# A change to a kernel

A Trainium2 kernel in raw Bass. Each change is traced through the code before it is run; then its result is given, and at the end why.

## The inputs

From the reference program:

~~~python
D_MODEL = 1024
BATCH = 1
SEQ = 256
DEPTH = 2
N_MEM = 256
HEAD_DIM = 64
ROPE_THETA = 500000.0
ROPE_FRACTION = 4
RMS_EPS = 1e-6
NEG_INF = -1e30
TINY = 1e-20
DSA_HEADS = 8
DSA_IDX_HEADS = 8
DSA_IDX_DIM = 32
DSA_TOPK = 256
DSA_QBLOCK = 128
MOBA_HEADS = 8
MOBA_BLOCK = 256
MOBA_TOPK = 3
MOBA_QBLOCK = 32
NSA_HEADS = 16
NSA_GROUPS = 4
NSA_CMP_LEN = 32
NSA_CMP_STRIDE = 16
NSA_SEL_LEN = 64
NSA_SEL_TOPK = 16
NSA_WINDOW = 512
NSA_QBLOCK = 32
NSA_FORCE = 1e4
MEM_HEADS = 4
MEM_HEAD_DIM = 128
D_FF = ((8 * D_MODEL + 3 * 256 - 1) // (3 * 256)) * 256
AB_SIZES = (DSA_HEADS * HEAD_DIM, HEAD_DIM, HEAD_DIM, DSA_IDX_HEADS * DSA_IDX_DIM, DSA_IDX_DIM, DSA_IDX_HEADS, MOBA_HEADS * HEAD_DIM, MOBA_HEADS * HEAD_DIM, MOBA_HEADS * HEAD_DIM)
AB_WIDTH = sum(AB_SIZES)
AB_MIX_WIDTH = (DSA_HEADS + MOBA_HEADS) * HEAD_DIM
C_SIZES = (NSA_HEADS * HEAD_DIM,) + (NSA_GROUPS * HEAD_DIM,) * 6 + (NSA_HEADS * 3,)
C_WIDTH = sum(C_SIZES)
C_MIX_WIDTH = NSA_HEADS * HEAD_DIM
def setup_inputs(seed=0):
    out = dict(first_inputs(seed))
    for name, value in second_inputs(seed + 1).items():
        if name != "x":
            out[name + "_2"] = value
    return out
def setup_inputs(seed=0):
    import zlib
    import numpy as np
    out = dict(_drawn_inputs(seed))
    spreads = {}
    factors = {'norm_mem': 8.0,
     'norm_mem_src': 8.0,
     'dsa_q_norm': 8.0,
     'dsa_k_norm': 8.0,
     'moba_q_norm': 8.0,
     'moba_k_norm': 6.549,
     'nsa_q_norm': 8.0,
     'nsa_kcmp_norm': 8.0,
     'nsa_ksel_norm': 8.0,
     'nsa_kwin_norm': 8.0,
     'nsa_cmp_pos_k': 8.0,
     'mem_q_norm': 8.0,
     'mem_k_norm': 8.0,
     'norm1_g_2': 3.481,
     'pool_scale_2': 8.0,
     'conv_b_2': 14.545,
     'rg_b_r_2': 44.74,
     'rg_b_i_2': 64.0,
     'norm2_g_2': 12.571,
     'router_group_b_2': 28.091,
     'router_expert_b_2': 44.747,
     'norm_f_g_2': 8.164}
    for name, (base, spread) in spreads.items():
        noise = np.random.default_rng([zlib.crc32(name.encode()), seed]).standard_normal(out[name].shape)
        drawn = base * np.exp(spread * noise) if base else spread * noise
        out[name] = jnp.asarray(drawn.astype(out[name].dtype))
    for name, factor in factors.items():
        out[name] = (out[name] * factor).astype(out[name].dtype)
    return out
~~~

## The kernel

This version passes the check below. Parts that the changes do not touch are left out, as marked.

~~~python
from contextlib import ExitStack
import math
import numpy as np
import concourse.bass as bass
from concourse import mybir
F32 = mybir.dt.float32
F32R = mybir.dt.float32r
I32 = mybir.dt.int32
ALU = mybir.AluOpType
ACT = mybir.ActivationFunctionType
AX = mybir.AxisListType.X
P = 128
T = 256
C = T // P
D = 1024
KC = D // P
DH = 64
FF = 2816
FB = 256
RING = 3
UNIT = 2048
# ... lines 22 to 49 left out
        self.unit, self.units, self.index = unit, -(-k // 4), index
# ... lines 51 to 53 left out
class Plan:
# ... lines 55 to 87 left out
        base = self.turns
# ... lines 89 to 105 left out
    def landed(self, u):
        e = self.experts_
        if u >= e.base:
            slot = e.raw_slot(u)
# ... lines 110 to 115 left out
        self.n, self.base, self.l, self.dmas = n, base, l, dmas
        self.first, self.last = 2, n - 1
class Experts:
    def __init__(self, base):
        self.base, self.end = base, base + 6 * N_RUN
# ... lines 121 to 123 left out
    def up(self, n):
# ... lines 125 to 130 left out
        self.n, self.per, self.first, self.outs, self.batch, self.banks = n, per, first, outs, batch, banks
# ... lines 132 to 135 left out
    def __init__(self, branches, scale, weight=None, first=None):
        self.branches, self.scale, self.weight, self.first = branches, scale, weight, first
        self.at = (0, branches[0].nk)
        self.width = branches[0].nk + branches[1].nk
def build(nc, a, out):
    ctx = ExitStack()
    with ctx:
# ... lines 143 to 147 left out
        def flag(name):
            if name not in flags:
                flags[name] = sem(name)
            return flags[name]
        raw = [sb(f"raw{i}", [P, UNIT]) for i in range(RING)]
        whi = [sb(f"whi{i}", [P, UNIT], F32R) for i in range(RING)]
        wlo = [sb(f"wlo{i}", [P, UNIT], F32R) for i in range(RING)]
        x = sb("x", [P, C, D])
        ahi, alo = sb("ahi", [P, KC, T], F32R), sb("alo", [P, KC, T], F32R)
        bhi, blo = sb("bhi", [P, KC, T], F32R), sb("blo", [P, KC, T], F32R)
# ... lines 158 to 178 left out
        row_scale, half_scale, half_scale2 = (sb(n, [P, C]) for n in ("row_scale", "half_scale", "half_scale2"))
# ... lines 180 to 186 left out
        silu = shared[:, 0:1024].rearrange("p (c a f) -> p c a f", c=C, a=2)
# ... lines 188 to 194 left out
        psum = [ctx.enter_context(nc.psum_tensor(f"bank{i}", [P, 512], F32)) for i in range(8)]
        G, TB, SCB = psum[0:4], psum[4:6], psum[6:8]
# ... lines 197 to 204 left out
        hi_done, lo_done, unit_used = (sem(n) for n in ("hi_done", "lo_done", "unit_used"))
# ... lines 206 to 211 left out
        ff_tanh, ff_silu, ff_turned, ff_hi, ff_lo = (sem(n) for n in ("ff_tanh", "ff_silu", "ff_turned", "ff_hi", "ff_lo"))
# ... lines 213 to 218 left out
        L = [{}, {}]
        M = [{}, {}]
        for l in range(2):
# ... lines 222 to 250 left out
            s["out"] = plan.product(a["ab_w_out" if l == 0 else "nsa_w_out"][0], D, evac="dve")
# ... lines 252 to 259 left out
            s["mo"] = plan.product(a["mem_w_o"][l], D, k=4, evac="dve")
            s["fturn"] = plan.turn(4, 1, 1)
            plan.turn_in_scores |= {s["fturn"] + 2, s["fturn"] + 3}
            s["ff"] = plan.blocks(FF // FB, 2, l)
            s["ff"].start = sum(b["ff"].n for b in L[:l])
# ... lines 265 to 272 left out
        N["pa"] = plan.product(a["proj_a_2"][0], D, k=4, evac="dve")
        N["pb"] = plan.product(a["proj_b_2"][0], D, evac="dve")
        N["oturn"] = plan.turn(4, 1, 1)
        N["out"] = plan.product(a["w_out_2"][0], D, evac="dve")
        N["h2turn"] = plan.turn(4, 1, 1)
        E = plan.experts()
        XN = zv(0, D)
# ... lines 280 to 283 left out
        MEMIN = feat[:, 0:2 * D].rearrange("p (c n) -> p c n", c=C)
# ... lines 285 to 295 left out
        GATE = z[:, 9088:9184].rearrange("p (c n) -> p c n", c=C)
# ... lines 297 to 304 left out
        POOLT = z[:, 4096:5120].rearrange("p (k t) -> p k t", t=T)
        IG = memo[:, 0:2048].rearrange("p (k t) -> p k t", t=T)
        GATEW = memo[:, 2048:4096].rearrange("p (a k n) -> p a k n", a=2, k=8)
        POOLW = shared[:, 1664:2176].rearrange("p (g n) -> p g n", g=4)
        SP4 = shared[:, 2176:2192]
        LAM = shared[:, 2192:2256].rearrange("p (a k) -> p a k", a=8)
# ... lines 311 to 316 stand in the diff
        YHI, YLO, PICK_T = AHI[:, 512:1536], ALO[:, 512:1536], AHI[:, 1536:1792]
        gate_tanh, hidden = shared[:, 0:512], shared[:, 512:1024]
        before_, ones, slot_ids = (z[:, P * i:P * i + P] for i in range(3))
        PICK = [z[:, 384 + 256 * i:640 + 256 * i].rearrange("p (c s) -> p c s", c=C) for i in range(2)]
        token_w = z[:, 904:914].rearrange("p (c n) -> p c n", c=C)
        gain_wide = z[:, 1024:2048]
# ... lines 323 to 328 left out
        def y_bank(g, n):
            return G[2 * (g % 2) + n]
        def rows_of(t_, g):
            return t_[:, :, P * (g % 2):P * (g % 2) + P]
        def bank_of(s, c):
            return G[2 * (s.index % 2) + c][:, 0:s.width]
        def turn_bank(n):
            return (SCB if n in plan.turn_in_scores else TB)[n % 2]
        def gain_of(g):
            return lambda k: cols[:, 0, 8 * g + k:8 * g + k + 1]
        def cmp_bank(c, half_):
            return (SCB if c == 0 else G[2 * ((L[1]["vg"][0].index + 1) % 2):])[half_]
# ... lines 341 to 359 left out
                 + [pair(Z0, AQ + P * i) for i in range(4)] + [pair(Z0, BQ + P * i) for i in range(4)]
                 + [pair(Z0, BK + P * i) for i in range(4)])
        JOBSQ = [pair(Z1, NQ + P * i) for i in range(8)]
        JOBSK = [pair(Z1, KSEL + P * i) for i in range(2)] + [pair(Z1, KWIN + P * i) for i in range(2)]
        JOBSC = [pair(Z1, KCMP + P * g) for g in range(4)]
        SQ1 = {name: feat[:, a_:a_ + C * n * DH].rearrange("p (c h d) -> p c h d", c=C, d=DH)
# ... lines 366 to 371 stand in the diff
            return G[2 * (1 - k // 4) + k % 2][DH * half_:DH * half_ + DH, T * (k // 2 % 2) + P * c:T * (k // 2 % 2) + P * c + P]
        def bank_chunks(k, apart):
            return slice(4 * (1 - k // 2) + k % 2, 4 * (1 - k // 2) + k % 2 + 3, 2) if apart else slice(2 * k, 2 * k + 2)
        def items0():
            out_ = []
            for q0, k0, one_key, bias, v0, dv, chunk in ((2048, 3072, False, causal, BV, DH, 4), (1024, 768, True, dsa_bias, AV, 0, 0)):
                for h in range(8):
                    r = slice(DH * (h % 2), DH * (h % 2) + DH)
# ... lines 380 to 388 left out
        def items1():
            out_ = []
            for h0 in (0, 2, 8, 10):
                for h, c in [(h0 + i + (4 + (i ^ 1) - i if second else 0), c) for i in range(2) for c in range(C) for second in range(2)]:
                    (jq, half_), g = place1(h), h // 4
                    r = slice(DH * half_, DH * half_ + DH)
# ... lines 395 to 402 left out
        def items_mem(l):
            return [Item([Branch(feat[:, T * h + P * c:T * h + P * (c + 1)], memk[l][:, h, :], T, zero[:, :],
                                 [memv[l][:, b, P * h:P * h + P] for b in range(C)],
                                 G[h // 2][:, T * (h % 2) + P * c:T * (h % 2) + P * c + P]) for c in range(C)], P ** -0.5)
# ... lines 407 to 419 left out
        def _(sp):
            def slot_free(u, static=True):
                if not static or u >= RING:
                    sp.wait_ge(lo_done, u - RING + 1)
            def load_expert(u, src):
                slot, m = E.raw_slot(u), u - E.base
                if m >= RING_E - RING:
                    sp.wait_ge(lo_done, u - RING_E + 1)
                sp.dma_start(RAW[slot].rearrange("p (k n) -> p k n", k=src.shape[1]), src).then_inc(raw_loaded[slot], 16)
            def load_experts():
# ... lines 430 to 432 left out
                def weights(name, n, k):
                    w = a[name][0].rearrange("(g i) r n -> g i r n", i=PER_GRP)
                    w = w[bass.ds(group, 1) if n >= N_EXP else slice(n // PER_GRP, n // PER_GRP + 1), n % PER_GRP]
# ... lines 436 to 454 left out
            def load_up(b, j, half, u, slot, static):
                slot_free(u, static)
                dst = raw[slot][:, :].rearrange("p (k a f) -> p k a f", k=4, a=2)
                for n in range(2):
                    src = a["ffn_w_in"][b.l, 512 * half:512 * half + 512, FF * n:FF * n + FF].rearrange("(k p) f -> p k f", p=P)
                    sp.dma_start(dst[:, :, n, :], src[:, :, bass.ds(j * FB, FB)]).then_inc(raw_loaded[slot], 16)
            def load_down(b, j, u, slot, static):
# ... lines 462 to 464 left out
                sp.dma_start(raw[slot][:, :].rearrange("p (r n) -> p r n", r=2), src).then_inc(raw_loaded[slot], 16)
# ... lines 466 to 480 left out
            def load(dst, src, name):
                sp.dma_start(dst, src).then_inc(flag(name), 16)
# ... lines 483 to 489 left out
            for n, s in enumerate(plan.loads):
# ... lines 491 to 508 left out
                if s is L[1]["keys"][0]:
                    sp.wait_ge(pved, L[0]["mheads"].outs + 4)
# ... lines 511 to 513 left out
                if s is N["in"][0]:
                    sp.wait_ge(pved, L[1]["mheads"].outs + 4)
# ... lines 516 to 522 left out
                if s is N["pb"][-1]:
                    sp.wait_ge(flag("lru_done"), 1)
                    sp.dma_start(gain_wide, a["norm2_g_2"].broadcast_to([P, D])).then_inc(flag("moe_gain_in"), 16)
# ... lines 526 to 530 left out
                    sp.dma_start(final_gain, a["norm_f_g_2"].rearrange("(a n) -> a n", a=1).broadcast_to([P, D])).then_inc(flag("final_gain_in"), 16)
# ... lines 532 to 536 left out
        def _(pool):
# ... lines 538 to 588 left out
            pool.wait_ge(slab_act, L[0]["in"][1].done_act)
            pool.wait_ge(slab_dve, L[0]["in"][1].done_dve)
# ... lines 591 to 616 left out
            for n, last in ((0, L[1]["q0turn"] + 2), (1, L[1]["q1turn2"] + 1)):
                pool.wait_ge(flag("q_plain1"), n + 1)
                pool.wait_ge(turned, last)
# ... lines 620 to 623 left out
            pool.wait_ge(pved, L[1]["mheads"].outs + 4)
# ... lines 625 to 651 left out
        def _(act):
            step = Chain(act, act_step)
            at = [0]
            def hi(u, slot, n, landed, static=True):
                act.wait_ge(raw_loaded[slot], landed)
                if not static or u >= RING:
                    act.wait_ge(unit_used, u - RING + 1)
                act.activation(whi[slot][:, 0:n], raw[slot][:, 0:n], ACT.Copy).then_inc(hi_done, 1)
# ... lines 660 to 664 left out
            def expert_hi(u):
                slot = plan.raw_slot(u)
                act.wait_ge(raw_loaded[slot], plan.landed(u))
                act.wait_ge(unit_used, u - RING + 1)
                act.activation(whi[u % RING][:, :], RAW[slot], ACT.Copy).then_inc(hi_done, 1)
            def product(slabs, dst, src=bank_of, scale=True, ahead=2):
                for s in slabs:
                    split_to(s.end + ahead)
                    if s.evac == "both":
                        act.wait_ge(unit_used, s.end)
                        act.activation(dst(s, 0), src(s, 0), ACT.Copy, scale=row_scale[:, 0:1] if scale is True else scale
                                       ).then_inc(slab_act, 1)
            def to_t(base, batches, gain, dst):
                for b in batches:
                    act.wait_ge(turned, base + b + 1)
                    bank = turn_bank(base + b)
                    for n in range(2):
                        k = 2 * b + n
                        ins = act.activation(dst[:, k, :], bank[:, T * n:T * n + T], ACT.Copy,
                                             scale=gain(k) if callable(gain) else gain)
                    ins.then_inc(turn_act, 1)
            def squares(src, tag, scratch=2048, first=0):
                for c in range(C):
                    ins = act.activation(z[:, scratch + D * c:scratch + D * c + D], src[:, c, :], ACT.Square,
                                         accum_out=sumsq[:, first + c:first + c + 1])
                ins.then_inc(flag("squared_" + tag), 1)
            def head_squares(parts, slabs, tag):
                act.wait_ge(slab_act, slabs[-1].done_act)
                act.wait_ge(slab_dve, slabs[-1].done_dve)
                for src, dst in parts:
                    ins = act.activation(dst, src, ACT.Square)
                ins.then_inc(flag("head_squares_" + tag), 1)
            def turn_copy(n, dst):
                act.wait_ge(turned, n + 1)
                act.activation(dst, turn_bank(n)[:, 0:dst.shape[1]], ACT.Copy).then_inc(turn_act, 1)
            def attention(items, run, banks, apart=False, between=None):
                n, per = run.n, run.per
                for t in range(0, n + 6, 2):
                    if t < n:
                        for i in (t, t + 1):
# ... lines 705 to 708 left out
                            for m in range(2):
                                a_, b_ = it.at[m], it.at[m] + it.branches[m].nk
                                ins = act.activation(run.prob[g % 4][:, a_:b_], run.masked[g % 2][:, a_:b_], ACT.Exp, scale=-1.0,
# ... lines 712 to 714 left out
                    if 0 <= t - 4 < n:
# ... lines 716 to 720 left out
                        act.activation(run.probt[1][:, 0:w], TB[(run.batch + i) % 2][:, 0:w], ACT.Copy).then_inc(turn_act, 1)
                    if between:
                        between(t)
                    if t >= 6 and (t - 4) % per == 0:
                        k = banks[(t - 4) // per - 1]
                        act.wait_ge(pved, run.outs + t - 4)
                        act.activation(ahi[:, bank_chunks(k, apart), :], G[k][:, :].rearrange("p (k t) -> p k t", k=2),
                                       ACT.Copy).then_inc(heads_hi, 1)
            def mem_attention(run, banks):
                for t in range(8):
                    if t < 4:
                        g = run.first + t
                        act.wait_ge(item_masked, g + 1)
                        for m in range(2):
                            ins = act.activation(run.prob[t][:, T * m:T * m + T], SCB[g % 2][:, T * m:T * m + T], ACT.Exp,
                                                 scale=mem_q_scale[:, m, t:t + 1], bias=mem_bias[:, t, m:m + 1],
# ... lines 737 to 739 left out
                    if 0 <= i < 4 and i % 2:
                        act.wait_ge(turned, run.batch + i + 1)
                        if i >= 2:
                            act.wait_ge(pved, run.outs + i - 1)
                        act.activation(run.probt[1], TB[(run.batch + i) % 2][:, :], ACT.Copy).then_inc(turn_act, 1)
                    if t >= 5 and t % 2:
                        k = banks[(t - 5) // 2]
# ... lines 747 to 786 stand in the diff
                    act.wait_ge(gathered, 2 * g + b + 1)
                    act.activation(rows_of(bhi, g)[:, 4 * b:4 * b + 4, :], y_bank(g, b)[:, :].rearrange("p (k s) -> p k s", k=4),
                                   ACT.Copy).then_inc(rows_hi, 1)
            def slot_weights(g):
                act.wait_ge(weights_gathered, g + 1)
                act.activation(SLOT_W[g % 2], SCB[1][:, 0:5], ACT.Copy).then_inc(weights_out, 1)
            def picks(g):
                act.wait_ge(picks_turned, g + 1)
                act.activation(PICK_T, SCB[1][:, 256:512], ACT.Copy).then_inc(picks_out, 1)
            def group_out(g):
                act.wait_ge(unit_used, E.down(PER_GRP * g + 3) + 2)
                for n in range(2):
                    act.activation(YHI[:, 512 * n:512 * n + 512], y_bank(g, n)[:, :], ACT.Copy).then_inc(y_hi, 1)
            def expert_tanh(n):
                act.wait_ge(unit_used, E.up(n) + 2)
# ... lines 802 to 804 left out
                act.activation(gate_tanh, TB[0][:, :], ACT.Tanh, scale=SLOT_W[n // PER_GRP % 2][:, 0:1]).then_inc(x_tanh, 1)
            def expert_hidden(n):
                act.wait_ge(x_turned, n + 1)
                act.activation(XFH, SCB[0][:, :].rearrange("p (r s) -> p r s", r=4), ACT.Copy).then_inc(x_hi, 1)
            def experts():
                for n in range(N_RUN + 1):
                    g, i = n // PER_GRP, n % PER_GRP
                    if n < N_RUN:
                        u = E.up(n)
# ... lines 814 to 840 left out
            def load(dst, src, name):
                act.dma_start(dst, src).then_inc(flag(name), 16)
# ... lines 843 to 847 left out
            for part in range(2):
                to_t(L[0]["hturn"], range(2 * part, 2 * part + 2), gain_of(G_MIX[0]), ahi)
# ... lines 850 to 853 left out
            for l in range(2):
# ... lines 855 to 861 left out
                if l == 0:
# ... lines 863 to 891 left out
                    for n in (1, 2):
                        for v in range(2):
                            split_to(kv[n].unit + v + RING)
                            for i in range(8 * n - 8 + 4 * v, 8 * n - 4 + 4 * v):
# ... lines 896 to 899 left out
                                act.activation(relu_out[g % 3][:, 0:nk], SCB[g % 2][:, 0:nk], ACT.Relu).then_inc(exped, 1)
# ... lines 901 to 909 left out
                else:
# ... lines 911 to 919 left out
                    act.activation(HIT, HID, ACT.Tanh, scale=0.5).then_inc(flag("cmp_tanh"), 1)
# ... lines 921 to 938 left out
                    act.activation(GATE, Z1[:, :, GT:C_W], ACT.Tanh, scale=0.5).then_inc(flag("gates_tanh"), 1)
# ... lines 940 to 963 left out
                for n in range(2):
                    product(s["mq"][n:n + 1], lambda s_, c: ZM[:, c, s_.c0:s_.c0 + 256], scale=1.0)
                    head_squares([(heads(ZM, 256 * n, 2, P), heads(zv(2048, 512), 256 * n, 2, P))], s["mq"][n:n + 1], f"memq{l}")
                    if n == 0:
                        for b in range(2):
                            act.wait_ge(turned, M[l]["kturn"] + 2)
                            act.activation(memo[:, 2048 * l + 512 * b:2048 * l + 512 * b + 512],
                                           TB[(M[l]["kturn"] + b) % 2][:, :], ACT.Copy).then_inc(turn_act, 1)
# ... lines 972 to 977 left out
                act.wait_ge(slab_dve, s["mo"][-1].done_dve)
# ... lines 979 to 998 left out
            for k in range(8):
# ... lines 1000 to 1004 left out
                act.activation(IG[:, k, :], bank[:, T:2 * T], ACT.Tanh, scale=0.5, bias=HB[:, 1, k:k + 1]).then_inc(turn_act, 1)
# ... lines 1006 to 1008 left out
            act.activation(ULT, RG, ACT.Exp, scale=-1.0).then_inc(flag("decay"), 1)
            act.wait_ge(flag("decay"), 1)
            act.activation(RG, RG, ACT.Tanh).then_inc(flag("decay_tanh"), 1)
# ... lines 1012 to 1014 left out
            act.activation(ZG, ZG, ACT.Tanh, scale=0.5).then_inc(flag("mix_gates"), 1)
            to_t(N["yturn"], range(2), lambda k: cols[:, 1, R_PS + k:R_PS + k + 1], ahi)
            act.wait_ge(flag("drive_squared"), 1)
            act.activation(RG, RG, ACT.Sqrt, scale=0.25).then_inc(flag("drive_scale"), 1)
            act.wait_ge(flag("lru_out"), 1)
            act.activation(bhi[:, :, :], ULT, ACT.Copy).then_inc(flag("lru_hi"), 1)
# ... lines 1021 to 1026 left out
            act.activation(rhi[:, :, :], route_w, ACT.Copy).then_inc(flag("router_hi"), 1)
# ... lines 1028 to 1034 left out
            act.activation(LOGITS_T, SCB[1][0:20, 0:T], ACT.Copy).then_inc(flag("logits_out"), 1)
# ... lines 1036 to 1046 left out
        def _(dve):
# ... lines 1048 to 1061 left out
            def product(slabs, dst, src=bank_of, scale=True, ahead=2):
                for s in slabs:
                    split_to(s.end + ahead)
                    dve.wait_ge(unit_used, s.end)
                    if s.evac == "both":
                        if scale is None:
                            dve.tensor_copy(dst(s, 1), src(s, 1)).then_inc(slab_dve, 1)
# ... lines 1069 to 1108 left out
            def row_scales(tag):
# ... lines 1110 to 1118 left out
                else:
                    dve.sem_inc(flag("row_scale_" + tag), 1)
# ... lines 1121 to 1132 left out
            def turns(base, n, dst):
                for b in range(n):
                    dve.wait_ge(turned, base + b + 1)
                    dve.tensor_copy(dst(b), turn_bank(base + b)[:, :]).then_inc(turn_dve, 1)
# ... lines 1137 to 1159 left out
            def head_scales(sq, n, tag, first, more=0):
# ... lines 1161 to 1163 left out
                dve.sem_inc(flag("head_scales"), 1)
            def attention(items, run, banks, apart=False, between=None, ahead=None):
                n, per = run.n, run.per
                for t in range(0, n + 6, 2):
                    for i in (t, t + 1):
# ... lines 1169 to 1176 left out
                        if i < n:
                            it, g = items[i], run.first + i
                            dve.wait_ge(scored, g + 1)
                            for m, b_ in enumerate(it.branches):
                                s_ = slice(it.at[m], it.at[m] + b_.nk)
                                ins = dve.tensor_tensor_reduce(run.masked[g % 2][:, s_], SCB[g % 2][:, s_], b_.bias, -it.scale,
# ... lines 1183 to 1186 left out
                    if 0 <= t - 4 < n:
# ... lines 1188 to 1192 left out
                        dve.tensor_copy(run.probt[0][:, 0:w], TB[(run.batch + i) % 2][:, 0:w]).then_inc(turn_dve, 1)
                    if between:
                        between(t)
                        between(t + 1)
                    if t >= 6 and (t - 4) % per == 0:
# ... lines 1198 to 1200 left out
                        dve.tensor_tensor(alo[:, bank_chunks(k, apart), :], G[k][:, :].rearrange("p (k t) -> p k t", k=2),
                                          ahi[:, bank_chunks(k, apart), :].bitcast(F32), ALU.subtract).then_inc(heads_lo, 1)
            def mem_q_norm(l, n):
# ... lines 1204 to 1208 left out
                step(dve.tensor_tensor(mem_q_scale[:, :, 2 * n:2 * n + 2], s_y[:, 0:2 * C].rearrange("p (c h) -> p c h", c=C),
                                       half_scale[:, :].unsqueeze(2).broadcast_to([P, C, 2]), ALU.mult))
            def mem_attention(l, run, second_turn, banks, first_out):
                for t in range(8):
                    if t < 4:
                        g = run.first + t
                        dve.wait_ge(scored, g + 1)
                        step(dve.tensor_reduce(mem_max[:, t, :], SCB[g % 2][:, :].rearrange("p (c n) -> p c n", c=C), AX, ALU.max))
# ... lines 1217 to 1230 left out
                    if 0 <= i < 4 and i % 2 == 0:
# ... lines 1232 to 1234 left out
                        dve.tensor_copy(run.probt[0], TB[(run.batch + i) % 2][:, :]).then_inc(turn_dve, 1)
                    if t >= 5 and t % 2:
                        k = banks[(t - 5) // 2]
                        dve.wait_ge(heads_hi, run.banks + (t - 5) // 2 + 1)
                        dve.tensor_tensor(alo[:, 2 * k:2 * k + 2, :], G[k][:, :].rearrange("p (k t) -> p k t", k=2),
                                          ahi[:, 2 * k:2 * k + 2, :].bitcast(F32), ALU.subtract).then_inc(heads_lo, 1)
            def ff_silu_(b, j, static=True):
                n = b.start + j
                for c in range(C):
# ... lines 1244 to 1258 stand in the diff
                ff_silu_(b, 0)
                split_to(b.base + 4)
                ff_hidden(b, 0)
                split_to(b.base + 6)
                ff_silu_(b, 1)
                split_to(b.base + 7)
                with dve.Fori(b.first, b.last) as j:
                    ff_hidden(b, j - 1)
                    for c in (1, 2):
                        lo(b.base + 3 * j + c, (b.base + c) % RING, UNIT)
                    ff_silu_(b, j, False)
                    lo(b.base + 3 * j + 3, (b.base + 3) % RING, UNIT)
                at[0] = b.base + 3 * b.last + 1
                for j in range(b.last, b.n):
                    ff_hidden(b, j - 1)
# ... lines 1274 to 1284 stand in the diff
                    ins.then_inc(flag(f"ff_added{l}"), 1)
            def pick_slots(g):
                if g >= 2:
                    dve.wait_ge(picks_turned, g - 1)
                for c in range(C):
                    if g < N_GRP:
# ... lines 1291 to 1295 left out
            def group_rows(g, banks=range(2)):
                for b in banks:
                    dve.wait_ge(rows_hi, 2 * g + b + 1)
                    dve.tensor_tensor(rows_of(blo, g)[:, 4 * b:4 * b + 4, :], y_bank(g, b)[:, :].rearrange("p (k s) -> p k s", k=4),
                                      rows_of(bhi, g)[:, 4 * b:4 * b + 4, :].bitcast(F32), ALU.subtract).then_inc(rows_lo, 1)
# ... lines 1301 to 1309 left out
            def expert_half(n):
# ... lines 1311 to 1313 left out
                dve.scalar_tensor_tensor(out=hidden, in0=gate_tanh, scalar=1.0, in1=TB[0][:, :], op0=ALU.add,
                                         op1=ALU.mult).then_inc(x_half, 1)
            def expert_silu(n):
                dve.wait_ge(unit_used, E.up(n) + 4)
                dve.wait_ge(x_half, n + 1)
                w = 1 + n % PER_GRP
                dve.scalar_tensor_tensor(out=hidden, in0=hidden, scalar=SLOT_W[n // PER_GRP % 2][:, w:w + 1], in1=TB[1][:, :],
                                         op0=ALU.mult, op1=ALU.mult).then_inc(x_silu, 1)
            def expert_hidden(n):
                dve.wait_ge(x_hi, n + 1)
                dve.tensor_tensor(XFL, SCB[0][:, :].rearrange("p (r s) -> p r s", r=4), XFH.bitcast(F32),
                                  ALU.subtract).then_inc(x_lo, 1)
            def experts():
                for n in range(N_RUN + 1):
                    g, i = n // PER_GRP, n % PER_GRP
                    if n < N_RUN:
                        u = E.up(n)
# ... lines 1331 to 1373 left out
            dve.tensor_copy(cols[:, 1, 0:68], SCB[0][:, 256:324]).then_inc(flag("cols_ready"), 1)
# ... lines 1375 to 1396 left out
            for l in range(2):
# ... lines 1398 to 1470 left out
                else:
# ... lines 1472 to 1474 left out
                    dve.sem_inc(flag("keys_normed"), 1)
# ... lines 1476 to 1493 left out
                    dve.tensor_copy(KCN[:, 0, :], SCB[1][:, 0:DH]).then_inc(flag("cmp_k_read"), 1)
# ... lines 1495 to 1498 left out
                    dve.sem_inc(flag("q_plain1"), 1)
# ... lines 1500 to 1504 left out
                    dve.sem_inc(flag("q_plain1"), 1)
# ... lines 1506 to 1526 left out
                    def compressed_prob(c):
# ... lines 1528 to 1531 left out
                        gate = GATE[:, c, :].rearrange("p (h b) -> p h b", b=3)[:, :, 0]
# ... lines 1533 to 1554 left out
                dve.sem_inc(flag("mem_k_normed"), 1)
# ... lines 1556 to 1648 left out
            dve.tensor_tensor(blo[:, :, :], ULT, bhi[:, :, :].bitcast(F32), ALU.subtract).then_inc(flag("lru_done"), 1)
# ... lines 1650 to 1693 left out
            dve.sem_inc(flag("group_hot"), 1)
# ... lines 1695 to 1748 left out
        def _(pe):
            def mm3(dst, lhi, llo, rhi_, rlo_, start, stop):
                pe.matmul(dst, lhi, rhi_, start=start, stop=False)
                pe.matmul(dst, lhi, rlo_, start=False, stop=False)
                return pe.matmul(dst, llo, rhi_, start=False, stop=stop)
            def unit_ready(u):
                pe.wait_ge(lo_done, u + 1)
            def product(slabs, lhi, llo, between=None, left=None, ready=None):
                group = 0
                for s in slabs:
# ... lines 1759 to 1762 left out
                    for i in range(s.units):
# ... lines 1764 to 1770 left out
                        for c in range(C):
# ... lines 1772 to 1774 left out
                            for k in range(nk):
                                kk = 4 * s.order[i] + k
                                ins = mm3(bank_of(s, c), lhi[:, kk, P * c:P * c + P], llo[:, kk, P * c:P * c + P],
                                          wh[:, k, :], wl[:, k, :], i + k == 0, 4 * i + k == s.k - 1)
                        ins.then_inc(unit_used, 1)
# ... lines 1780 to 1814 left out
            def attention(items, run, between=None):
                n = run.n
                for t in range(0, n + 6, 2):
                    if t < n:
# ... lines 1819 to 1821 left out
                        for m in range(2):
                            for i in (t, t + 1):
                                it = items[i]
                                b_ = it.branches[m]
                                ins = pe.matmul(SCB[(run.first + i) % 2][:, it.at[m]:it.at[m] + b_.nk], b_.q, b_.k, start=True, stop=True)
                                if m == 1:
                                    ins.then_inc(scored, 1)
                    if between:
                        between(t)
# ... lines 1831 to 1854 left out
            def mem_attention(items, run, s_):
                for t in range(8):
                    if t < 4:
# ... lines 1858 to 1861 left out
                        for m, b_ in enumerate(it.branches):
                            ins = pe.matmul(SCB[g % 2][:, it.at[m]:it.at[m] + b_.nk], b_.q, b_.k, start=True, stop=True)
# ... lines 1864 to 1877 left out
                        emptied(run.batch + i + 1)
                        for m, b_ in enumerate(items[i].branches):
                            for b, v in enumerate(b_.v):
                                a_ = T * m + P * b
                                ins = pe.matmul(b_.out, v, run.probt[i % 2][:, a_:a_ + P], start=b == 0, stop=b == C - 1)
                        ins.then_inc(pved, 1)
# ... lines 1884 to 1902 stand in the diff
            def ff_turn(b, j, static=True):
                n = b.start + j
                pe.wait_ge(ff_silu, n + 1)
                if not static or n >= 1:
                    pe.wait_ge(ff_lo, n)
                for f in range(2):
# ... lines 1909 to 1928 stand in the diff
                    ff_turn(b, j - 1, False)
                    ff_up(b, j, False)
                    ff_down(b, j - 1, s, u=b.base + 3 * j + 1)
# ... lines 1932 to 1940 stand in the diff
            pe.wait_ge(flag("rows_in"), 16 * 16)
            pe.transpose(SCB[0][:, 0:C], pos_r[:, :], ident[0:C, 0:C])
            pe.transpose(SCB[0][:, 128:208], rows[:, 0, :], ident[0:80, 0:80])
            pe.transpose(SCB[0][:, 256:324], rows[0:68, 1, :], ident[0:68, 0:68]).then_inc(flag("positions_turned"), 1)
            for l in range(2):
                s = L[l]
                if l == 0:
# ... lines 1948 to 1955 left out
                    product(s["in"], ahi, alo, left=s["hturn"], between=in_between)
                    product(M[0]["kv"][0:1], bhi, blo, left=mem_turn[0], between=second_mem)
# ... lines 1958 to 1963 left out
                    def two_logits(group):
                        for i in range(index_item[0], index_item[0] + 2):
                            c, h, g = i // 8, i % 8, s["index"] + i
                            r = slice(32 * (h % 4), 32 * (h % 4) + 32)
                            if i >= 2:
                                pe.wait_ge(exped, g - 1)
                            pe.matmul(SCB[g % 2][:, 0:P * (c + 1)], feat[r, T * (h // 4) + P * c:T * (h // 4) + P * c + P],
# ... lines 1971 to 1973 left out
                    product(M[0]["kv"][1:2], bhi, blo, two_logits)
                    pe.wait_ge(flag("qk_ready0"), 3)
                    turns(s["qturn"] + 6, JOBS0[12:16], drain=False)
                    product(M[1]["kv"][0:1], ahi, alo, two_logits, left=mem_turn[1])
                    product(M[1]["kv"][1:2], ahi, alo)
# ... lines 1979 to 1983 left out
                    attention(items0(), s["heads"], between=banks_free)
                else:
                    half_t(s["hturn"], 0, xsrc, flag("ff_added0"), 1)
                    def keys_between(group):
# ... lines 1988 to 1993 left out
                        if group == 13:
                            emptied(s["posturn"] + 1)
                            pe.wait_ge(flag("cmp_weights_in"), 32)
                            for j in range(CMP_LEN):
                                for n in range(2):
                                    r = slice(DH * n, DH * n + DH)
                                    ins = pe.matmul(SCB[n][0:DH, 0:75].rearrange("p (g n) -> p g n", g=5), CMPW[r, j, :],
                                                    KCVT[r, :, j:j + CMP_STRIDE * (N_CMP - 1) + 1:CMP_STRIDE], start=j == 0, stop=j == CMP_LEN - 1)
                            ins.then_inc(flag("cmp_w1_done"), 1)
                    def q1_between(group):
                        if group == 0:
                            pe.wait_ge(flag("cmp_silu"), 1)
                            pe.matmul(SCB[1][:, 0:DH], HIT[:, 0, :, :].rearrange("p g n -> p (g n)"), w2[:, 0, :],
# ... lines 2007 to 2052 left out
                product(s["out"], ahi, alo, ready=lambda i: pe.wait_ge(heads_lo, s["heads"].banks + 2 * i + 2),
                        between=lambda group:
# ... lines 2055 to 2120 left out
            pe.matmul(SCB[0][:, 128:256], ones, before_, start=True, stop=True).then_inc(flag("slot_ids"), 1)
# ... lines 2122 to 2131 left out
            def rank_tokens():
# ... lines 2133 to 2138 left out
                pe.matmul(TB[0][:, 8:12], ones, ghot[:, 1, :], start=False, stop=True).then_inc(flag("ranked"), 1)
# ... lines 2140 to 2177 left out
            def expert_up(n, bank, u):
                g = n // PER_GRP
                for h in range(2):
# ... lines 2181 to 2183 left out
                    slot = (u + h) % RING
                    for k in range(4):
                        kk = 4 * h + k
                        ins = mm3(bank[:, :], rows_of(bhi, g)[:, kk, :], rows_of(blo, g)[:, kk, :],
                                  whi[slot][:, 512 * k:512 * k + 512], wlo[slot][:, 512 * k:512 * k + 512], kk == 0, kk == KC - 1)
                    ins.then_inc(unit_used, 1)
# ... lines 2190 to 2196 left out
            def expert_down(n):
                g, u = n // PER_GRP, E.down(n)
                pe.wait_ge(x_lo, n + 1)
                for h in range(2):
                    unit_ready(u + h)
                    slot = (u + h) % RING
# ... lines 2203 to 2208 left out
                    ins.then_inc(unit_used, 1)
# ... lines 2210 to 2259 left out
~~~

## The check

Each version is built for the chip and then run in the instruction-level simulator with its race detector on. The run must end, and the outputs must be finite and agree with the reference within bounds. A version can fail by a data race, a semaphore race, a deadlock, NaN or inf, wrong values, a read of memory that it has not written, or a refusal by the build. The simulator fills memory that was never written with NaN and refuses most reads of bytes that still belong to an earlier tile.

## Change 1, to the kernel above

~~~diff
--- before.py
+++ after.py
@@ -311,6 +311,7 @@
         HB = shared[:, 2256:2272].rearrange("p (a k) -> p a k", a=2)
         GELU = [z[:, a_:a_ + 1024].rearrange("p (k t) -> p k t", t=T) for a_ in (6144, 8192)]
         FHI, FLO = ahi[:, 0:2, :], alo[:, 0:2, :]
+        LAST_HI, LAST_LO = ahi[:, 2:4, :], alo[:, 2:4, :]
         RAW = [r[:, :] for r in raw] + [memo[:, 0:UNIT], memo[:, UNIT:2 * UNIT], feat[:, 1024:1024 + UNIT], feat[:, 3072:3072 + UNIT]]
         AHI, ALO = (t_[:, :, :].rearrange("p k t -> p (k t)") for t_ in (ahi, alo))
         XFH, XFL = (t_[:, 0:512].rearrange("p (r s) -> p r s", r=4) for t_ in (AHI, ALO))
@@ -366,6 +367,8 @@
                for name, a_, n in (("q0", 2048, 8), ("q1", 3072, 8), ("sel", 4096, 4), ("win", 4608, 4))}
         ROPET1 = feat[:, 4608:5120]
         JOBSM = [pair(ZM, P * i) for i in range(4)]
+        def up_bank(b, j, c):
+            return G[2 * (L[b.l]["mo"][0].index % 2) + c] if isinstance(j, int) and j == 0 else TB[c]
         def head_out(k, half_, c):
             return G[k // 2][DH * half_:DH * half_ + DH, T * (k % 2) + P * c:T * (k % 2) + P * c + P]
         def head_out1(k, half_, c):
@@ -747,40 +750,40 @@
                         act.wait_ge(pved, run.outs + t - 3)
                         act.activation(ahi[:, 2 * k:2 * k + 2, :], G[k][:, :].rearrange("p (k t) -> p k t", k=2),
                                        ACT.Copy).then_inc(heads_hi, 1)
-            def ff_up_out(j, static=True):
+            def ff_up_out(b, j, static=True):
                 for c in range(C):
                     if c == 0:
                         act.wait_ge(unit_used, ff_gu_unit(j))
                         if not static or ff_n(j) >= 1:
                             act.wait_ge(ff_silu, ff_n(j))
-                    act.activation(silu[:, c, 0, :], TB[c][:, 0:FB], ACT.Tanh, scale=half_scale[:, c:c + 1]).then_inc(ff_tanh, 1)
-            def ff_hidden(j):
+                    act.activation(silu[:, c, 0, :], up_bank(b, j, c)[:, 0:FB], ACT.Tanh, scale=half_scale[:, c:c + 1]).then_inc(ff_tanh, 1)
+            def ff_hidden(j, dst=FHI):
                 act.wait_ge(ff_turned, ff_n(j) + 1)
-                act.activation(FHI, SCB[0][:, :].rearrange("p (f t) -> p f t", f=2), ACT.Copy).then_inc(ff_hi, 1)
+                act.activation(dst, SCB[0][:, :].rearrange("p (f t) -> p f t", f=2), ACT.Copy).then_inc(ff_hi, 1)
             def blocks(b):
                 nonlocal ff_n, ff_gu_unit
                 ff_n = lambda j: b.start + j
                 ff_gu_unit = lambda j: b.base + 2 if isinstance(j, int) and j == 0 else b.base + 3 * j + 1
                 split_to(b.base + 3)
-                ff_up_out(0)
+                ff_up_out(b, 0)
                 split_to(b.base + 4)
                 ff_hidden(0)
                 split_to(b.base + 6)
-                ff_up_out(1)
+                ff_up_out(b, 1)
                 split_to(b.base + 7)
                 with act.Fori(b.first, b.last) as j:
                     ff_hidden(j - 1)
                     for c in (1, 2):
                         hi(b.base + 3 * j + c, (b.base + c) % RING, UNIT, landed_at(b, j, c), False)
-                    ff_up_out(j, False)
+                    ff_up_out(b, j, False)
                     hi(b.base + 3 * j + 3, (b.base + 3) % RING, UNIT, landed_at(b, j, 3), False)
                 at[0] = b.base + 3 * b.last + 1
                 for j in range(b.last, b.n):
                     ff_hidden(j - 1)
                     split_to(b.base + min(3 * j + 3, 3 * b.n))
-                    ff_up_out(j)
+                    ff_up_out(b, j)
                     split_to(b.base + min(3 * j + 4, 3 * b.n))
-                ff_hidden(b.n - 1)
+                ff_hidden(b.n - 1, LAST_HI)
             ff_n = ff_gu_unit = None
             def group_rows(g, banks=range(2)):
                 for b in banks:
@@ -1244,15 +1247,15 @@
                     dve.wait_ge(ff_tanh, 2 * n + c + 1)
                     if c == 0 and (not static or n >= 1):
                         dve.wait_ge(ff_turned, n)
-                    gate, up, t1 = TB[c][:, 0:FB], TB[c][:, FB:2 * FB], silu[:, c, 1, :]
+                    gate, up, t1 = up_bank(b, j, c)[:, 0:FB], up_bank(b, j, c)[:, FB:2 * FB], silu[:, c, 1, :]
                     dve.scalar_tensor_tensor(out=t1, in0=silu[:, c, 0, :], scalar=1.0, in1=gate, op0=ALU.add,
                                              op1=ALU.mult).then_inc(flag("silu_half"), 1)
                     dve.wait_ge(flag("silu_half"), 2 * n + c + 1)
                     ins = dve.scalar_tensor_tensor(out=t1, in0=t1, scalar=half_scale2[:, c:c + 1], in1=up, op0=ALU.mult, op1=ALU.mult)
                 ins.then_inc(ff_silu, 1)
-            def ff_hidden(b, j):
+            def ff_hidden(b, j, hi_=FHI, dst=FLO):
                 dve.wait_ge(ff_hi, b.start + j + 1)
-                dve.tensor_tensor(FLO, SCB[0][:, :].rearrange("p (f t) -> p f t", f=2), FHI.bitcast(F32),
+                dve.tensor_tensor(dst, SCB[0][:, :].rearrange("p (f t) -> p f t", f=2), hi_.bitcast(F32),
                                   ALU.subtract).then_inc(ff_lo, 1)
             def blocks(b):
                 split_to(b.base + 3)
@@ -1274,11 +1277,11 @@
                     split_to(b.base + min(3 * j + 3, 3 * b.n))
                     ff_silu_(b, j)
                     split_to(b.base + min(3 * j + 4, 3 * b.n))
-                ff_hidden(b, b.n - 1)
+                ff_hidden(b, b.n - 1, LAST_HI, LAST_LO)
             def add_blocks(b, l):
                 split_to(b.base + 3 * b.n + 2)
-                dve.wait_ge(unit_used, b.base + 3 * b.n)
                 for n in range(2):
+                    dve.wait_ge(flag(f"ff_summed{l}"), n + 1)
                     for c in range(C):
                         xs = x[:, c, 512 * n:512 * n + 512]
                         ins = dve.tensor_tensor(xs, xs, G[2 * c + n][:, :], ALU.add)
@@ -1884,19 +1887,21 @@
             def ff_up(b, j, static=True, between=None):
                 u0 = b.base + 3 * j - (0 if isinstance(j, int) and j == 0 else 1)
                 s0 = b.base % RING if isinstance(j, int) and j == 0 else (b.base - 1) % RING
-                if not static or b.start + j >= 1:
+                if not static or (b.start + j >= 1 and j != 1):
                     pe.wait_ge(ff_silu, b.start + j)
                 for half_ in range(2):
                     unit_ready(u0 + half_)
                     if between and half_:
                         emptied(b.left + 4)
+                    if static and j == 1 and half_:
+                        ff_turn(b, 0)
                     slot = (s0 + half_) % RING
                     for c in range(C):
                         if between and half_ == 0 and c == 1:
                             between()
                         for k in range(4):
                             kk = 4 * half_ + k
-                            ins = mm3(TB[c][:, :], bhi[:, kk, P * c:P * c + P], blo[:, kk, P * c:P * c + P],
+                            ins = mm3(up_bank(b, j, c)[:, :], bhi[:, kk, P * c:P * c + P], blo[:, kk, P * c:P * c + P],
                                       whi[slot][:, 512 * k:512 * k + 512], wlo[slot][:, 512 * k:512 * k + 512],
                                       kk == 0, kk == KC - 1)
                     ins.then_inc(unit_used, 1)
@@ -1909,20 +1914,32 @@
                     for c in range(C):
                         ins = pe.transpose(SCB[0][:, T * f + P * c:T * f + P * c + P], silu[:, c, 1, P * f:P * f + P], ident[:, :])
                 ins.then_inc(ff_turned, 1)
-            def ff_down(b, j, slot, first=False, last=False, u=None):
+            def ff_down(b, j, slot, first=False, u=None, between=None):
                 pe.wait_ge(ff_lo, b.start + j + 1)
                 unit_ready(u)
                 for c in range(C):
+                    if between and c:
+                        between()
                     for f in range(2):
                         for n in range(2):
                             w = slice(D * f + 512 * n, D * f + 512 * n + 512)
                             ins = mm3(G[2 * c + n][:, :], ahi[:, f, P * c:P * c + P], alo[:, f, P * c:P * c + P],
-                                      whi[slot][:, w], wlo[slot][:, w], first and f == 0, last and f == 1)
+                                      whi[slot][:, w], wlo[slot][:, w], first and f == 0, False)
                 ins.then_inc(unit_used, 1)
+            def ff_down_last(b, slot, u):
+                pe.wait_ge(ff_lo, b.start + b.n)
+                unit_ready(u)
+                for n in range(2):
+                    for c in range(C):
+                        for f in range(2):
+                            w = slice(D * f + 512 * n, D * f + 512 * n + 512)
+                            ins = mm3(G[2 * c + n][:, :], LAST_HI[:, f, P * c:P * c + P], LAST_LO[:, f, P * c:P * c + P],
+                                      whi[slot][:, w], wlo[slot][:, w], False, f == 1)
+                    ins.then_inc(flag(f"ff_summed{b.l}"), 1)
+                pe.sem_inc(unit_used, 1)
             def blocks(b, between=None):
                 s = (b.base + 1) % RING
                 ff_up(b, 0, between=between)
-                ff_turn(b, 0)
                 ff_up(b, 1)
                 ff_down(b, 0, s, first=True, u=b.base + 4)
                 with pe.Fori(b.first, b.last) as j:
@@ -1932,9 +1949,8 @@
                 for j in range(b.last, b.n):
                     ff_turn(b, j - 1)
                     ff_up(b, j)
-                    ff_down(b, j - 1, s, u=b.base + 3 * j + 1)
-                ff_turn(b, b.n - 1)
-                ff_down(b, b.n - 1, (b.base + 3 * b.n - 1) % RING, last=True, u=b.base + 3 * b.n - 1)
+                    ff_down(b, j - 1, s, u=b.base + 3 * j + 1, between=(lambda: ff_turn(b, b.n - 1)) if j == b.n - 1 else None)
+                ff_down_last(b, (b.base + 3 * b.n - 1) % RING, b.base + 3 * b.n - 1)
             pe.wait_ge(flag("masks_ready"), 1)
             half_t(L[0]["hturn"], 0, xsrc, flag("x_in"), 16)
             pe.wait_ge(flag("positions_float"), 1)
~~~

### Trace

1. The hunks in order.
   - `LAST_HI, LAST_LO`: chunks 2:4 of `ahi`/`alo`.
   - `up_bank`: block 0's up product goes to the G pair of `L[l]["mo"][0]`; other blocks stay in TB.
   - ACT: `ff_up_out` takes `b` and reads `up_bank`; `ff_hidden` takes a destination; the last call uses `LAST_HI`.
   - DVE: silu reads `up_bank`; the last `ff_hidden` uses `LAST_HI`/`LAST_LO`; `add_blocks` waits `ff_summed{l}` per half instead of `unit_used`.
   - PE `ff_up`: the `ff_silu` wait is dropped for j = 1, `ff_turn(b, 0)` is placed between j = 1's halves, and the destination is `up_bank`.
   - PE `ff_down`: it gains `between` and loses `last`. `ff_down_last` is new: n-major, two `ff_summed` increments, then `pe.sem_inc(unit_used, 1)`.
   - PE `blocks`: the last turn sits inside the down product of block n-2.

2. Block sizes. FF // FB = 11, so n = 11, first = 2, last = 10. Blocks 0 and 1 are static, 2 to 9 are the loop and 10 is static. Units: up 0 uses base+0,1; up 1 uses +2,+3; down 0 uses +4; up 10 uses +29,+30; down 9 uses +31; down 10 uses +32. In the loop `static` is False, so `j == 1` and `j != 1` are never evaluated on the register; `up_bank` tests `isinstance(j, int)` first.

3. Does block 0 overwrite a live G bank? UNIT 2048 over four k gives 512 columns, so `mo` has two slabs, on opposite pairs if their indices are consecutive. Up 0's first half reads `bhi` chunks 0 to 3, columns 0 to 511 of x, the columns to which slab `mo[0]` contributes. The turn behind those chunks needs that slab added to x, so its pair has been read. Slab `mo[1]` may still be draining, but from the other pair. The exact wait is in left-out lines; the data dependence supports the choice.

4. Does up 1 overwrite TB too early? Its `ff_silu` wait is gone, but block 0's gate and up values are now in G. The older readers of TB are fturn batches 0 and 1. The retained `emptied(b.left + 4)` in up 0's second half, when `between` is passed, precedes up 1 on PE. In the second layer, `start + 0 >= 1` still makes up 0 wait `ff_silu` 11. This closes.

5. Does `ff_turn(b, 0)` between the halves deadlock? PE issues up 0, half 0 of up 1 (unit base+2), then waits `ff_silu` start+1.
   - ACT runs `split_to(b.base + 3)`; unit base+2 needs `unit_used` base, so it precedes the block. Then `ff_up_out(b, 0)` waits `unit_used` base+2, met by up 0.
   - DVE makes silu 0 from both tanh increments. PE turns.
   - ACT `split_to(b.base + 4)` needs only base+1 for unit base+3, and precedes `ff_hidden(0)`. PE half 1 then runs.
   - `split_to(b.base + 6)` needs at most base+3, met by half 0 of up 1.
   No cycle. The transpose writes SCB[0] while the TB groups are open; the banks differ, so their accumulation bits are untouched.

6. Does down 0 clobber block 0's up values in G? It waits `ff_lo` start+1, which follows `ff_hi`, `ff_turned` and `ff_silu`, the last after both tanh reads and the DVE reads. Its f = 0 matmuls carry start into all four banks. Ordered.

7. At j = 2, `ff_turn(b, 1, False)` waits `ff_silu` start+2 and `ff_lo` start+1, so SCB[0] is read out. Up 2 waits `ff_silu` start+2, so TB is free. The counts are as before.

8. The tail, j = 10. PE: turn 9, up 10, down 9 for c = 0, turn 10, down 9 for c = 1, down 10. Turn 10 waits `ff_silu` start+11 and `ff_lo` start+10. ACT's `split_to(base + 33)` needs `unit_used` base+30 for unit base+32, met by the first half of up 10; `ff_up_out` waits base+31, met by the second. Neither needs down 9 to finish, so no cycle.

9. Does block 10's hidden overwrite block 9's? Turn 10 completes while down 9's c = 1 matmuls still read `ahi[:, 0:2]`. ACT writes `ahi[:, 2:4]` and DVE `alo[:, 2:4]`, which are disjoint. The last earlier readers of chunks 2:4 on PE are mo's matmuls, which precede turn 10 on PE; the Trainium skill states on its TensorE page that matmuls start and complete in program order. The names match: ACT `LAST_HI`, DVE `LAST_HI` to `LAST_LO`, PE both.

10. The final sum. Each of four banks gets f = 0 then f = 1, with stop only at f = 1; `first` applied only in down 0. After n = 0 banks G[0], G[2] are complete and `ff_summed` is 1; after n = 1 G[1], G[3] give 2. `add_blocks` at n = 0 reads exactly G[0], G[2] while PE writes G[1], G[3]. No bank is shared, and the values are the same sum.

11. May the next layer overwrite LAST or G too early? `ff_added` is incremented once per n, so the first increment covers only n = 0. The next `half_t` waits 1 and transposes on PE behind every down 10 matmul, so `turned` implies that those are complete before `to_t` writes `ahi`. DVE's n = 1 read of G[1], G[3] against the next product was possible before the change as well; its guard is in left-out lines and DVE's position after the sums is unchanged.

12. Is `pe.sem_inc(unit_used, 1)` safe? The Trainium skill's PSUM page warns that a sequencer-only increment does not wait for earlier matmuls to complete. The increment makes the count base+33, and the first refill of unit base+32's slot is unit base+35. ACT's `hi(base+35)` comes after `to_t` for the next turn where lines show that order, hence after `turned`, which covers the matmuls. DVE's `split_to(b.base + 3 * b.n + 2)` stops at unit base+34.

13. One window stays: `hi(base+34)` needs count base+32, which down 9's last matmul should supply. If the increment overtook that matmul, the refill of slot (base+31) % 3 could come early. Down 10's matmuls wait on `ff_lo` start+11 and there are 24 of them before the increment, yet nothing explicit holds it behind down 9's completion. The DVE `sem_inc` on printed lines often follows a chained step, so it gives no direct cover. Whether the check orders a PE increment behind that engine's matmuls is not visible.

14. Operands: the DVE instructions still take one PSUM input, ACT reads PSUM from partition 0, and float32r views are kept. No tensor is added, only two semaphores.

15. No certain fault is found. The riskiest new access is block 10's hidden write during down 9, closed by `ahi[:, 2:4, :]` being disjoint from `FHI`. The remaining doubt is the standalone PE increment, which would appear as a race on `whi` or `unit_used`. The forecast is a pass, with that reservation.

Verdict before the run: it passes the check (chance of passing: 71 in 100).

### Result

The version failed with a semaphore race.

~~~text
SemaphoreRace: PE (I-7084) increments semaphore 109:unit_used from 60 to 61 and is not ordered after Activation (I-1540)'s wait for it >= 60, which can be met by PE (I-7057) (incremented it to 60) and also by this update: on hardware the wait may pass after either.
~~~

## Trying a fix

Step 13 found it: PE (I-7084) is likely `pe.sem_inc(unit_used, 1)`, raising 60 to 61; PE (I-7057) is likely down 9's last matmul, and Activation (I-1540) waits for 60. The repair must put that increment on the last matmul; half 1 of `add_blocks` can wait for it.

~~~diff
--- before.py
+++ after.py
@@ -1282,5 +1282,8 @@
                 split_to(b.base + 3 * b.n + 2)
                 for n in range(2):
-                    dve.wait_ge(flag(f"ff_summed{l}"), n + 1)
+                    if n == 0:
+                        dve.wait_ge(flag(f"ff_summed{l}"), 1)
+                    else:
+                        dve.wait_ge(unit_used, b.base + 3 * b.n)
                     for c in range(C):
                         xs = x[:, c, 512 * n:512 * n + 512]
@@ -1936,6 +1939,5 @@
                             ins = mm3(G[2 * c + n][:, :], LAST_HI[:, f, P * c:P * c + P], LAST_LO[:, f, P * c:P * c + P],
                                       whi[slot][:, w], wlo[slot][:, w], False, f == 1)
-                    ins.then_inc(flag(f"ff_summed{b.l}"), 1)
-                pe.sem_inc(unit_used, 1)
+                    ins.then_inc(unit_used if n else flag(f"ff_summed{b.l}"), 1)
             def blocks(b, between=None):
                 s = (b.base + 1) % RING
~~~

Every `unit_used` increment in the blocks again rides on a matmul, and matmuls complete in order, so count base+33 follows base+32. `ff_summed` reaches 1 for G[0] and G[2]; the second half waits for base+33, the value that the code waited for before the change. Totals are unchanged and each matmul carries one increment. The remaining risk is a fault that this race hid, mainly at block 0's G banks, whose guards are left out. Chance of passing: 86 in 100.

The patched version passed the check.

The run confirms that the race is gone and that the check finds no other fault behind it; the patched version was not run on a chip. The patch cures the fault and gives up no overlap. "must put" is too strong: PE could wait for `ff_summed` 2 before `pe.sem_inc(unit_used, 1)`. "Totals are unchanged" holds for `unit_used`; `ff_summed` now ends at 1, not 2. Only the last matmul of each half of `ff_down_last` carries an increment, not each matmul. No hunk was tested alone.

## Why change 1 failed

The deciding rule is on the Trainium skill's PSUM page: an increment attached to a matmul fires on its completion, while one on a sequencer-only instruction can fire earlier. Before the change, `ff_down`'s own `ins.then_inc(unit_used, 1)` gave that protection. By that page a chip can be harmed: Activation could rewrite `whi[2]` (62 % 3 = 59 % 3) while block 9's down product still reads it.

The trace in hindsight. Step 13 reached the exact pair, "`hi(base+34)` needs count base+32", and found that "nothing explicit holds it behind down 9's completion". It then closed with "is not visible", and step 15 forecast a pass. The rule was already cited in step 12. The 24 matmuls ahead of the increment are a delay, not an order: with the 12 of block 9's c = 1 half they make 36, under the 64-deep TensorE queue that the skill gives. The `ff_lo` wait covers the hidden values and turn 10, not those 12 matmuls, which follow turn 10.

Step 12 asked only who consumes count base+33, through unit base+35, and so passed over the earlier wait for base+32 that the same increment can meet. The unit counts in steps 2, 5 and 8 hold.

To carry over. When an increment moves from the last matmul to a standalone `sem_inc` on a counting semaphore, test it against waits for the previous count as well as its own. Against waits for the previous count, it is safe when it is ordered after that wait, or after the increments that the wait counted, for example when PE first waits for the earlier matmul's completion. With neither order, the standalone increment can arrive first.
